# Re-timing of the projection phase: job order, and the rates and start points of the interleaved scan, index-score and top-k work

A Trainium2 kernel in Tile, reviewed for correctness before it was run.

## The reference

~~~python
import math
import jax, jax.numpy as jnp
from jax import lax
import numpy as np
D_MODEL = 1024
BATCH = 1
SEQ = 1024
DEPTH = 1
CHUNK = 64
QBLK = 128
EPS = 1e-6
NEG = -1e30
SSM_WIDTH = D_MODEL
SSM_GROUP = 16
SSM_GROUPS = SSM_WIDTH // SSM_GROUP
SSM_STATE = 64
DT_MIN = 1e-3
DT_MAX = 1e-1
N_HEADS = 8
HEAD_DIM = 128
N_KV_HEADS = 2
Q_PER_KV = N_HEADS // N_KV_HEADS
ATT_WIDTH = N_HEADS * HEAD_DIM
KV_WIDTH = N_KV_HEADS * HEAD_DIM
IDX_HEADS = 16
IDX_DIM = 64
TOPK_MAX = 256
ROPE_THETA = 500000.0
ATT_ROT = HEAD_DIM // 4
IDX_ROT = IDX_DIM // 4
FFN_HIDDEN = -(-8 * D_MODEL // (3 * 256)) * 256
SPLIT_SIZES = (SSM_WIDTH, ATT_WIDTH, KV_WIDTH, KV_WIDTH, IDX_HEADS * IDX_DIM, IDX_DIM, IDX_HEADS, D_MODEL, D_MODEL)
IN_WIDTH = SSM_WIDTH + ATT_WIDTH + 2 * KV_WIDTH + IDX_HEADS * IDX_DIM + IDX_DIM + IDX_HEADS + 2 * D_MODEL
kernel_name = 'hybrid_s5_dsa_gated_block'
def _split_points():
    pts, acc = [], 0
    for s in SPLIT_SIZES[:-1]:
        acc += s
        pts.append(acc)
    return pts
def _rmsnorm(x, g):
    xf = x.astype(jnp.float32)
    y = xf * lax.rsqrt(jnp.mean(xf * xf, axis=-1, keepdims=True) + EPS)
    return (y * g.astype(jnp.float32)).astype(x.dtype)
def _rope_partial(x, pos, rot_dim):
    half = rot_dim // 2
    inv_freq = ROPE_THETA ** (-jnp.arange(half, dtype=jnp.float32) / half)
    ang = pos.astype(jnp.float32)[:, None] * inv_freq[None, :]
    cos = jnp.cos(ang)[:, None, :]
    sin = jnp.sin(ang)[:, None, :]
    xr = x[..., :rot_dim].astype(jnp.float32)
    x1, x2 = xr[..., :half], xr[..., half:]
    rot = jnp.concatenate([x1 * cos - x2 * sin, x1 * sin + x2 * cos], axis=-1).astype(x.dtype)
    return jnp.concatenate([rot, x[..., rot_dim:]], axis=-1)
def _s5_branch(u, a_re, a_im, log_dt, b_re, b_im, c_re, c_im, d_skip, w_glu):
    bsz, L, _ = u.shape
    f32 = jnp.float32
    uf = u.astype(f32).reshape(bsz, L, SSM_GROUPS, SSM_GROUP)
    dt = jnp.exp(log_dt.astype(f32))[:, None]
    ar = a_re.astype(f32)
    ai = a_im.astype(f32)
    mag = jnp.exp(ar * dt)
    lb_re = mag * jnp.cos(ai * dt)
    lb_im = mag * jnp.sin(ai * dt)
    num_re = lb_re - 1.0
    num_im = lb_im
    den = ar * ar + ai * ai
    f_re = (num_re * ar + num_im * ai) / den
    f_im = (num_im * ar - num_re * ai) / den
    bu_re = jnp.einsum('blgc,gpc->lbgp', uf, b_re.astype(f32))
    bu_im = jnp.einsum('blgc,gpc->lbgp', uf, b_im.astype(f32))
    x_re = f_re * bu_re - f_im * bu_im
    x_im = f_re * bu_im + f_im * bu_re
    shp = (L, 1, SSM_GROUPS, SSM_STATE)
    a_s_re = jnp.broadcast_to(lb_re, shp)
    a_s_im = jnp.broadcast_to(lb_im, shp)
    def combine(e1, e2):
        a1r, a1i, b1r, b1i = e1
        a2r, a2i, b2r, b2i = e2
        return (a2r * a1r - a2i * a1i,
                a2r * a1i + a2i * a1r,
                a2r * b1r - a2i * b1i + b2r,
                a2r * b1i + a2i * b1r + b2i)
    _, _, h_re, h_im = lax.associative_scan(combine, (a_s_re, a_s_im, x_re, x_im), axis=0)
    y = (jnp.einsum('lbgp,gcp->blgc', h_re, c_re.astype(f32))
         - jnp.einsum('lbgp,gcp->blgc', h_im, c_im.astype(f32))
         + d_skip.astype(f32) * uf)
    y = jax.nn.gelu(y.reshape(bsz, L, SSM_WIDTH))
    y = y * jax.nn.sigmoid(y @ w_glu.astype(f32))
    return y.astype(u.dtype)
def _dsa_branch(q, k, v, qi, ki, wi, pos):
    bsz, L, _ = q.shape
    f32 = jnp.float32
    k_sel = min(TOPK_MAX, L // 4)
    nblk = L // QBLK
    q = _rope_partial(q.reshape(bsz, L, N_HEADS, HEAD_DIM), pos, ATT_ROT)
    k = _rope_partial(k.reshape(bsz, L, N_KV_HEADS, HEAD_DIM), pos, ATT_ROT)
    v = v.reshape(bsz, L, N_KV_HEADS, HEAD_DIM)
    qi = _rope_partial(qi.reshape(bsz, L, IDX_HEADS, IDX_DIM), pos, IDX_ROT)
    ki = _rope_partial(ki.reshape(bsz, L, 1, IDX_DIM), pos, IDX_ROT)[:, :, 0].astype(f32)
    key_chunk = pos // CHUNK
    def to_blocks(a):
        return jnp.moveaxis(a.reshape((bsz, nblk, QBLK) + a.shape[2:]), 1, 0)
    def block_fn(args):
        qb, qib, wb, qpos = args
        rel = jnp.einsum('bqhd,bsd->bqhs', qib.astype(f32), ki) * (IDX_DIM ** -0.5)
        score = jnp.einsum('bqhs,bqh->bqs', jax.nn.relu(rel), wb.astype(f32) * (IDX_HEADS ** -0.5))
        allowed = key_chunk[None, :] <= (qpos // CHUNK)[:, None]
        score = jnp.where(allowed[None], score, NEG)
        top_val, top_idx = lax.top_k(score, k_sel)
        valid = top_val > 0.5 * NEG
        kg = jax.vmap(lambda kk, ii: kk[ii])(k, top_idx)
        vg = jax.vmap(lambda vv, ii: vv[ii])(v, top_idx)
        qg = qb.reshape(bsz, QBLK, N_KV_HEADS, Q_PER_KV, HEAD_DIM)
        s = jnp.einsum('bqgrd,bqkgd->bqgrk', qg, kg).astype(f32) * (HEAD_DIM ** -0.5)
        s = jnp.where(valid[:, :, None, None, :], s, NEG)
        p = jax.nn.softmax(s, axis=-1).astype(v.dtype)
        o = jnp.einsum('bqgrk,bqkgd->bqgrd', p, vg)
        return o.reshape(bsz, QBLK, ATT_WIDTH)
    out = lax.map(block_fn, (to_blocks(q), to_blocks(qi), to_blocks(wi), pos.reshape(nblk, QBLK)))
    return jnp.moveaxis(out, 0, 1).reshape(bsz, L, ATT_WIDTH)
def setup_inputs(seed: int = 0) -> dict:
    key = jax.random.key(seed)
    ks = jax.random.split(key, 19)
    f32 = jnp.float32
    G, P, C = SSM_GROUPS, SSM_STATE, SSM_GROUP
    def nrm(k, shape, scale):
        return jax.random.normal(k, shape, f32) * scale
    x = nrm(ks[0], (BATCH, SEQ, D_MODEL), 1.0)
    norm1_g = 1.0 + nrm(ks[1], (DEPTH, D_MODEL), 0.02)
    w_in = nrm(ks[2], (DEPTH, D_MODEL, IN_WIDTH), D_MODEL ** -0.5)
    a_re = -0.5 * jnp.exp(nrm(ks[3], (DEPTH, G, P), 0.02))
    a_im = math.pi * jnp.arange(P, dtype=f32) + nrm(ks[4], (DEPTH, G, P), 0.02)
    log_dt = jax.random.uniform(ks[5], (DEPTH, G), f32, math.log(DT_MIN), math.log(DT_MAX))
    b_re = nrm(ks[6], (DEPTH, G, P, C), (2 * C) ** -0.5)
    b_im = nrm(ks[7], (DEPTH, G, P, C), (2 * C) ** -0.5)
    c_re = nrm(ks[8], (DEPTH, G, C, P), P ** -0.5)
    c_im = nrm(ks[9], (DEPTH, G, C, P), P ** -0.5)
    d_skip = nrm(ks[10], (DEPTH, G, C), 1.0)
    w_glu = nrm(ks[11], (DEPTH, SSM_WIDTH, SSM_WIDTH), SSM_WIDTH ** -0.5)
    w_branch_a = nrm(ks[12], (DEPTH, SSM_WIDTH, D_MODEL), SSM_WIDTH ** -0.5)
    w_branch_b = nrm(ks[13], (DEPTH, ATT_WIDTH, D_MODEL), ATT_WIDTH ** -0.5)
    w_out = nrm(ks[14], (DEPTH, D_MODEL, D_MODEL), D_MODEL ** -0.5)
    norm2_g = 1.0 + nrm(ks[15], (DEPTH, D_MODEL), 0.02)
    w_ffn_in = nrm(ks[16], (DEPTH, D_MODEL, 2 * FFN_HIDDEN), D_MODEL ** -0.5)
    w_ffn_out = nrm(ks[17], (DEPTH, FFN_HIDDEN, D_MODEL), FFN_HIDDEN ** -0.5)
    norm_f_g = 1.0 + nrm(ks[18], (D_MODEL,), 0.02)
    return {'x': x, 'norm1_g': norm1_g, 'w_in': w_in, 'a_re': a_re, 'a_im': a_im, 'log_dt': log_dt,
            'b_re': b_re, 'b_im': b_im, 'c_re': c_re, 'c_im': c_im, 'd_skip': d_skip, 'w_glu': w_glu,
            'w_branch_a': w_branch_a, 'w_branch_b': w_branch_b, 'w_out': w_out, 'norm2_g': norm2_g,
            'w_ffn_in': w_ffn_in, 'w_ffn_out': w_ffn_out, 'norm_f_g': norm_f_g}
def reference(x, norm1_g, w_in, a_re, a_im, log_dt, b_re, b_im, c_re, c_im, d_skip, w_glu,
              w_branch_a, w_branch_b, w_out, norm2_g, w_ffn_in, w_ffn_out, norm_f_g):
    L = x.shape[1]
    pos = jnp.arange(L, dtype=jnp.int32)
    split_pts = _split_points()
    for i in range(DEPTH):
        h = _rmsnorm(x, norm1_g[i])
        proj = h @ w_in[i]
        u, q, k, v, qi, ki, wi, ga, gb = jnp.split(proj, split_pts, axis=-1)
        ya = _s5_branch(u, a_re[i], a_im[i], log_dt[i], b_re[i], b_im[i], c_re[i], c_im[i], d_skip[i], w_glu[i])
        yb = _dsa_branch(q, k, v, qi, ki, wi, pos)
        merged = jax.nn.sigmoid(ga) * (ya @ w_branch_a[i]) + jax.nn.sigmoid(gb) * (yb @ w_branch_b[i])
        x = x + merged @ w_out[i]
        h2 = _rmsnorm(x, norm2_g[i])
        g, up = jnp.split(h2 @ w_ffn_in[i], [FFN_HIDDEN], axis=-1)
        x = x + (jax.nn.silu(g) * up) @ w_ffn_out[i]
    return _rmsnorm(x, norm_f_g)
_drawn_inputs = setup_inputs
def setup_inputs(seed=0):
    import zlib
    import numpy as np
    out = dict(_drawn_inputs(seed))
    spreads = {}
    factors = {'norm1_g': 5.656,
     'a_re': 8.0,
     'a_im': 2.877,
     'log_dt': 2.972,
     'b_re': 4.045,
     'b_im': 4.095,
     'c_re': 4.086,
     'c_im': 4.062,
     'norm2_g': 3.934,
     'norm_f_g': 2.908}
    for name, (base, spread) in spreads.items():
        noise = np.random.default_rng([zlib.crc32(name.encode()), seed]).standard_normal(out[name].shape)
        drawn = base * np.exp(spread * noise) if base else spread * noise
        out[name] = __import__('jax').numpy.asarray(drawn.astype(out[name].dtype))
    for name, factor in factors.items():
        out[name] = (out[name] * factor).astype(out[name].dtype)
    return out
~~~

## The kernel before

This version passed the check below.

Parts that the change does not touch are left out, as marked.

~~~python
import math
from contextlib import ExitStack
import concourse.bass as bass
import concourse.tile as tile
from concourse import mybir
from concourse._compat import with_exitstack
F32 = mybir.dt.float32
F32R = mybir.dt.float32r
I32 = mybir.dt.int32
BF16 = mybir.dt.bfloat16
AF = mybir.ActivationFunctionType
OP = mybir.AluOpType
AX = mybir.AxisListType
PSUM = bass.MemoryType.PSUM
P = 128
D = 1024
L = 1024
KT = 8
EPS = 1e-6
NEG = -1e30
TOPK = 256
NA = 4
QSCALE = 1.0 / math.sqrt(128.0)
TINY = 2.0 ** -126
LIM = -4.9999996974480125e+29
FFN = 2816
FT = FFN // P
T_KI, T_V, T_U, T_Q, T_QI, T_GA, T_GB, T_GLU, T_BRA, T_BRB, T_OUT, T_FFN = (
    0, 3, 5, 13, 21, 29, 37, 45, 53, 61, 69, 77)
C2A, C2B = 0.0019352436065673828, 6.357301884918343e-08
I2PH, I2PL = 0.15911865234375, 3.629074853961356e-05
BRA0 = 28
SSV = 5
GPW = 4
YJ = 28
S5R = (2, 3, 3)
RAWT = None
LATE = (3, 2, 1, 0)
FP = (6, 7)
IDXR = (2, 3, 2, 2)
TK0 = 21
BRA1 = (2,)
BRB0 = 9
PGB = 4
BRB1 = 4
@with_exitstack
def block_kernel(ctx, tc, xT, gv, wk, wfo, rope, s5s, s5b, s5c, ldt, dsk, cst, cm, out):
    nc = tc.nc
    V, S, G, PE, SP = nc.vector, nc.scalar, nc.gpsimd, nc.tensor, nc.sync
    const = ctx.enter_context(tc.tile_pool(name="const", bufs=1))
    dram = ctx.enter_context(tc.tile_pool(name="dram", bufs=1, space=bass.MemoryType.DRAM))
    wp = ctx.enter_context(tc.tile_pool(name="wp", bufs=2))
    pg = ctx.enter_context(tc.tile_pool(name="pg", bufs=PGB, space=PSUM))
    px = ctx.enter_context(tc.tile_pool(name="px", bufs=8 - PGB, space=PSUM))
    gvt = const.tile([P, 3, KT], F32, name="gvt")
    S.dma_start(out=gvt, in_=gv)
    ones = const.tile([P, 1], F32, name="ones")
    V.memset(ones, 1.0)
    warm = const.tile([P, 1], F32, name="warm")
    S.activation(warm, ones, AF.Copy)
    ident = const.tile([P, P], F32, name="ident")
    S.dma_start(out=ident, in_=cst[0])
    def dm(eng, out, in_):
        eng.dma_start(out=out.bitcast(F32), in_=in_.bitcast(F32))
    def r32(ap):
        return ap.bitcast(F32)
    n_w, wx = [0], []
    def load_w(t, kt=KT, src=None, eng=None):
        raw = wp.tile([P, KT, P], F32, tag="raw", name="raw")
        SP.dma_start(out=raw[:, :kt], in_=wk[t] if src is None else src)
        pool = wx[0] if wx and n_w[0] % 3 == 2 else wp
        n_w[0] += 1
        hi = pool.tile([P, KT, P], F32R, tag="whi", name="whi")
        lo = pool.tile([P, KT, P], F32R, tag="wlo", name="wlo")
        (eng or S.copy)(hi[:, :kt], raw[:, :kt])
        V.tensor_tensor(lo[:, :kt], raw[:, :kt], r32(hi[:, :kt]), op=OP.subtract)
        return hi, lo
    POOLW = G.tensor_copy
    def rstd_bcast(pool, ss, dst, cols, keep=None, pool2=None):
        n = (cols.stop - cols.start) // P
        pp, tag = pool2 or (px, "x")
        sm = pp.tile([P, 512], F32, tag=tag, name="ssm")
        for j in range(n):
            PE.matmul(sm[:, j:j + 1], ss[:, cols.start + j * P:cols.start + (j + 1) * P], ones,
                      start=True, stop=True)
        v = pool.tile([P, 8], F32, tag="rs_v", name="rs_v")
        r = pool.tile([P, 8], F32, tag="rs_r", name="rs_r")
        t = pool.tile([P, 8], F32, tag="rs_t", name="rs_t")
        v, r, t = v[:, :n], r[:, :n], t[:, :n]
        V.tensor_scalar(v, sm[:, :n], 1.0 / D, EPS, op0=OP.mult, op1=OP.add)
        S.activation(t, v, AF.Sqrt)
        V.reciprocal(r, t)
        V.tensor_tensor(t, r, r, op=OP.mult)
        V.tensor_tensor(t, t, v, op=OP.mult)
        V.tensor_scalar(t, t, -0.5, 1.5, op0=OP.mult, op1=OP.add)
        V.tensor_tensor(r, r, t, op=OP.mult)
        if keep:
            for o, f in keep:
                V.tensor_scalar(o, r, f, None, op0=OP.mult)
        for j0 in range(0, n, 4):
            w = min(4, n - j0)
            bc = pp.tile([P, 512], F32, tag=tag, name="bc")
            for j in range(w):
                PE.matmul(bc[:, j * P:(j + 1) * P], r[:, j0 + j:j0 + j + 1].to_broadcast([P, P]), ident,
                          start=True, stop=True)
            S.copy(dst[:, cols.start + j0 * P:cols.start + (j0 + w) * P], bc[:, :w * P])
    H0, H1 = slice(0, 512), slice(512, 1024)
    ALL = slice(0, L)
    HALVES = [H0, H1]
    off = [0]
    for i in range(2, 8):
        off.append(off[-1] + P * (i + 1))
    mp = tc.alloc_tile_pool(name="mp", bufs=1)
    sc = mp.tile([P, off[-1]], F32, name="sc")
    seg = lambda i: sc[:, off[i - 2]:off[i - 1]]
    rqi = mp.tile([P, KT], F32, name="rqi")
    rq = mp.tile([P, KT], F32, name="rq")
    nrq = mp.tile([P, KT], F32, name="nrq")
    cmz = mp.tile([P, 256], F32, name="cmz")
    V.memset(cmz[:, :P], 0.0)
    S.dma_start(out=cmz[:, P:], in_=cm)
    hp = tc.alloc_tile_pool(name="hp", bufs=1)
    h_hi = hp.tile([P, KT, L], F32R, name="h_hi")
    h_lo = hp.tile([P, KT, L], F32R, name="h_lo")
    rb = hp.tile([P, L], F32, name="rb")
    def head(first_w):
        with tc.tile_pool(name="xp", bufs=1, side="right") as xp:
            ss = [xp.tile([P, L], F32, name=f"ss{j}") for j in range(2)]
            ws = []
            for k in range(KT):
                x = (xp.tile([P, L], F32, tag="x", name="x", bufs=4) if k < 4 else
                     ep.tile([P, L], F32, tag=("eh", "el")[k % 2], name="x"))
                SP.dma_start(out=x, in_=xT[k * P:(k + 1) * P])
                if k < len(first_w):
                    ws.append(load_w(first_w[k]))
                g = gvt[:, 0, k:k + 1]
                S.activation(h_hi[:, k], x, AF.Copy, scale=g)
                V.scalar_tensor_tensor(h_lo[:, k], x, g, r32(h_hi[:, k]), op0=OP.mult, op1=OP.subtract)
                if k == 0:
                    G.tensor_tensor(ss[0], x, x, op=OP.mult)
                elif k == SSV:
                    S.activation(ss[1], x, AF.Square)
                else:
                    S.activation(x, x, AF.Square)
                    e, j = (G, 0) if k < SSV else (V, 1)
                    e.tensor_tensor(ss[j], ss[j], x, op=OP.add)
            V.tensor_tensor(ss[0], ss[0], ss[1], op=OP.add)
            rstd_bcast(xp, ss[0], rb, slice(0, L), [(rqi, 0.125), (rq, QSCALE), (nrq, -QSCALE)])
        return ws
    kscr = dram.tile([2, 2, P, L], F32R, name="kscr")
    vscr = dram.tile([2, KT, P, 256], F32R, name="vscr")
    qscr = dram.tile([KT, P, 8, 2, P], F32R, name="qscr")
    qiscr = dram.tile([2, 64, 16, 768], F32R, name="qiscr")
    gscr = dram.tile([2, KT, P, L], F32, name="gscr")
    mascr = dram.tile([KT, P, L], F32, name="mascr")
    oscr = dram.tile([2, P, 8, 512], F32R, name="oscr")
    mscr = dram.tile([KT, P, 512], F32, name="mscr")
    x2scr = dram.tile([KT, P, L], F32, name="x2scr")
    hscr = dram.tile([FT, P, L], F32, name="hscr")
    uscr = [dram.tile([8, P, P], F32, name=f"uscr{b}") for b in range(8)]
    yscr = [dram.tile([P, 8, P], F32, name=f"yscr{b}") for b in range(8)]
    ep = tc.alloc_tile_pool(name="ep", bufs=2, side="right")
    tk = tc.alloc_tile_pool(name="tk", bufs=1, side="right")
    ip = tc.alloc_tile_pool(name="ip", bufs=1, side="right")
    ki1 = ip.tile([P, L], F32R, name="ki1")
    ki2 = ip.tile([P, L], F32R, name="ki2")
    wq = ip.tile([P, 6, 16], F32, name="wq")
    def split(hi, lo, src):
        S.copy(hi, src)
        V.tensor_tensor(lo, src, r32(hi), op=OP.subtract)
    def split_rb(hi, lo, ps, c):
        t = ep.tile([P, 512], F32, tag="et", name="et")[:, :c.stop - c.start]
        V.tensor_tensor(t, ps, rb[:, c], op=OP.mult)
        S.copy(hi, t)
        V.tensor_tensor(lo, t, r32(hi), op=OP.subtract)
        return t
    def gemm(ws, act, evac, chunks=HALVES, pool=None):
        hi, lo = ws
        for c in chunks:
            n = c.stop - c.start
            full = px.tile([P, 512], F32, tag="x", name="gx") if pool else pg.tile([P, 512], F32, tag="g", name="g")
# ... lines 182 to 190 left out
    H = (h_hi, h_lo)
    def hilo(width=L):
        hi = ep.tile([P, L], F32R, tag="eh", name="eh")
        lo = ep.tile([P, L], F32R, tag="el", name="el")
        return hi[:, :width], lo[:, :width]
    def table(tag, k, c):
        t = rp.tile([P, 512], F32, tag=tag, name=tag)[:, :c.stop - c.start]
        S.dma_start(out=t, in_=rope[k, :, c])
        return t
    def job_ki(ws):
        ra = rp.tile([P, L], F32, tag="t3", name="ra")
        def evac(c, ps):
# ... lines 203 to 205 left out
            xs = rp.tile([P, 512], F32, tag="t4", name="xs")
# ... lines 207 to 221 left out
    def job_kn(j, ws, pool=None):
        hi, lo = hilo()
        pw = px.tile([P, 512], F32, tag="x", name="pw") if j == 0 else None
# ... lines 225 to 239 left out
    def rope2(x1, x2, c, s):
        n = x1.shape[1]
        t1 = rp.tile([P, 512], F32, tag="t4", name="t1")[:, :n]
        t2 = rp.tile([P, 512], F32, tag="t5", name="t2")[:, :n]
# ... lines 244 to 249 left out
    QC = [slice(256, 640), slice(640, 1024)]
    def heads_job(base, b1, b2, tab, chunks, w, t0, put):
        def jobs(b):
            xt = rp.tile([P, L], F32, tag=("t2" if b == b1 else "t3"), name="xt")[:, :w]
# ... lines 254 to 278 left out
    def job_u(b):
        o = ep.tile([P, L], F32, tag="eh", name="uo")
# ... lines 281 to 285 left out
    def job_gate(w, m):
        o = ep.tile([P, L], F32, tag="eh", name="go")
# ... lines 288 to 290 left out
    def job_v(d):
        o = ep.tile([P, L], F32, tag="eh", name="vo")
        gemm(load_w(T_V + d), H, lambda c, ps: V.tensor_tensor(o[:, c], ps, rb[:, c], op=OP.mult))
        hi, lo = hilo()
        for c in range(2):
            pv = px.tile([P, 512], F32, tag="x", name="pv")
# ... lines 297 to 307 left out
    def job_idx(h):
        st = ip.tile([P, 768], F32R, tag="st", name="st", bufs=2)
        dm(SP, st, qiscr[:, :, h].rearrange("a d t -> (a d) t"))
        for i in range(2, 8):
            for c in pieces(i):
                n = c.stop - c.start
                ps = px.tile([P, 512], F32, tag="x", name="ips")[:, :n]
# ... lines 315 to 323 left out
    scp = tc.alloc_tile_pool(name="scp", bufs=1, side="right")
    GR = 64
    wr = scp.tile([P, GR, 9], F32, name="wr")
    wi = scp.tile([P, GR, 9], F32, name="wi")
    wfr = scp.tile([P, GR, 8], F32, name="wfr")
    wfs = scp.tile([P, GR, 8], F32, name="wfs")
    r8 = scp.tile([P, GR], F32, name="r8")
    qh = scp.tile([P, GR // 2], F32, name="qh")
    ql = scp.tile([P, GR // 2], F32, name="ql")
    cvec = scp.tile([P, P], F32, name="cvec")
    hpi = scp.tile([P, 1], F32, name="hpi")
    dk = scp.tile([16, GR], F32, name="dk")
    toep = [scp.tile([P, 4, P], F32, name=f"toep{j}") for j in range(2)]
    MAGIC = 12582912.0
    TWO_PI_S = 6.2831850
    def s5_consts():
        tp = sct
        n_t = [0]
        def T():
            n_t[0] += 1
            return tp.tile([P, GR], F32, name=f"c{n_t[0]}")
# ... lines 345 to 347 left out
        MU, AD, SU = OP.mult, OP.add, OP.subtract
        ai2 = tp.tile([P, 2, GR], F32, name="ai2")
# ... lines 350 to 361 left out
        def expm1_parts(x):
            n, r, q, e = T(), T(), T(), T()
            ei = tp.tile([P, GR], I32, name=f"ei{n_t[0]}")
# ... lines 365 to 416 left out
        u1 = tp.tile([P, GR, 4], F32, name="u1")
        u2 = tp.tile([P, GR, 4], F32, name="u2")
# ... lines 419 to 441 left out
        rh = tp.tile([P, GR], F32R, name="rh")
# ... lines 443 to 458 left out
    def s5_angles(b, sp):
        MU, AD, SU = OP.mult, OP.add, OP.subtract
        gt = G.tensor_tensor
        W = [P, 4, P]
        t1, t2 = [sp.tile(W, F32, tag=t, name=t) for t in ("t1", "t2")]
        t3 = sp.tile([P, 4, 9, 16], F32, tag="m2", name="t3").rearrange("p g s c -> p (g s c)")[:, :512]
# ... lines 465 to 475 left out
    def s5_half(b, hf, sp, U, ang):
        g0 = b * 8 + hf * 4
        gs = slice(g0, g0 + 4)
        MU, AD, SU = OP.mult, OP.add, OP.subtract
        gt = G.tensor_tensor
        W = [P, 4, P]
        def T(tag, bufs=1):
            return sp.tile(W, F32, tag=tag, name=tag, bufs=bufs)
        bco = lambda t, e0, n: t[:, gs, e0:e0 + n, None].to_broadcast([P, 4, n, 16])
        bb = sp.tile([P, 2, 4, 16], F32, tag="bb", name="bb")
        cc = sp.tile([P, 2, 4, 16], F32, tag="cc", name="cc")
# ... lines 487 to 490 left out
        m2 = sp.tile([P, 4, 9, 16], F32, tag="m2", name="m2")
        bt = sp.tile([P, 4, 8, 16], F32, tag="bt", name="bt")
# ... lines 493 to 495 left out
        ct1 = sp.tile([P, 4, 9, 16], F32, tag="ct1", name="ct1", bufs=2)
# ... lines 497 to 500 left out
        pt = px.tile(W, F32, tag="x", name="s5t")
# ... lines 502 to 504 left out
        pk = px.tile(W, F32, tag="x", name="s5k")
        for g in range(4):
            PE.matmul(pk[:16, g], bt[:, g, 7], ct1[:, g, 0:8], start=True, stop=True)
        kt = sp.tile([16, 4, P], F32, tag="kt", name="kt")
        dd = sp.tile([16, 4, 16], F32, tag="dd", name="dd")
# ... lines 510 to 523 left out
        pa = px.tile(W, F32, tag="x", name="s5a")
# ... lines 525 to 539 left out
        py = px.tile(W, F32, tag="x", name="s5y")
# ... lines 541 to 543 left out
        ys = sp.tile(W, F32, tag="ys", name="ys")
# ... lines 545 to 547 left out
    def s5_batch(b, sp):
        U = sp.tile([P, 8, P], F32, tag="U", name="U", bufs=1)
# ... lines 550 to 554 left out
    def topk():
        bits = tk.tile([P, 6], I32, name="bits")
        cand = tk.tile([P, 6], I32, name="cand")
        cnt = tk.tile([P, 6], F32, name="cnt")
        thr = tk.tile([P, 6], F32, name="thr")
        msk = tk.tile([P, 6], I32, name="msk")
        lim = tk.tile([P, 6], F32, name="lim")
        junk = tk.tile([P, L], BF16, name="junk")
        junk2 = tk.tile([P, L], BF16, name="junk2")
        zero = tk.tile([P, 1], F32, name="zero")
# ... lines 565 to 604 left out
        for i in range(7, 1, -1):
            n = P * (i + 1)
            x, t = seg(i), thr[:, i - 2:i - 1]
            eq = ep.tile([P, L], F32, tag="eh", name="eq")
            pre = ep.tile([P, L], F32, tag="el", name="pre")
# ... lines 610 to 618 left out
    def job_glu(m, ya):
        def evac(c, ps):
            sg = ep.tile([P, 512], F32, tag="et", name="sg")
            t = ep.tile([P, 512], F32, tag="et", name="yt")
# ... lines 623 to 627 left out
    def gate_in(w, m, c):
        t = ep.tile([P, L], F32, tag="eh", name="gate")[:, :c.stop - c.start]
# ... lines 630 to 641 left out
    def branch_a(ya):
        nxt = load_w(T_BRA, eng=POOLW)
        for m in range(8):
            ws, gt_ = nxt, gate_in(0, m, ALL)
            for c in HALVES:
                ps = pg.tile([P, 512], F32, tag="g", name="g")
# ... lines 648 to 652 left out
    def branch_b(ob, c, put):
        nxt = load_w(T_BRB)
        for m in range(8):
            ws, gt_ = nxt, gate_in(1, m, c)
            ma = ep.tile([P, L], F32, tag="el", name="ma")[:, :512]
# ... lines 658 to 660 left out
            ps = pg.tile([P, 512], F32, tag="g", name="g")
# ... lines 662 to 665 left out
    def scores(i, g, kk, at, pr):
        nk = P * (i + 1)
        q = at.tile([P, 4, 2, P], F32R, tag="q", name="q", bufs=2)
        dm(SP, q, qscr[i, :, 4 * g:4 * g + 4])
        mask = cmz[:, P * (1 - i):] if i < 2 else seg(i)
        mx = at.tile([P, 4, 4], F32, tag="mx", name="mx", bufs=2)
        for h in range(4):
            p = at.tile([P, L], F32, tag="p", name="p", bufs=8)
            pc = pieces(i)
            for n, c in enumerate(pc):
                ps = px.tile([P, 512], F32, tag="x", name="sps")[:, :c.stop - c.start]
# ... lines 677 to 679 left out
                V.tensor_tensor_reduce(p[:, c], ps, mask[:, c], scale=1.0,
                                       scalar=(-3e38 if n == 0 else mx[:, h, n - 1:n]),
                                       op0=OP.add, op1=OP.max, accum_out=mx[:, h, n:n + 1])
            n = len(pc)
            V.tensor_scalar(mx[:, h, 2:3], mx[:, h, n - 1:n], nrq[:, i:i + 1], None, op0=OP.mult)
            S.activation(p[:, :nk], p[:, :nk], AF.Exp, bias=mx[:, h, 2:3], scale=rq[:, i:i + 1],
# ... lines 686 to 691 left out
            pr.append(p)
            yield
    n_fl = [0]
    def weighted(i, g, vv, at, pr, ob):
        def flip(kb):
            pt = pg.tile([P, 512], F32, tag="g", name="pt")
            for h in range(4):
                PE.transpose(pt[:, h * P:(h + 1) * P], pr[h][:, kb * P:(kb + 1) * P], ident)
            n_fl[0] += 1
            th, tl = ([at.tile([P, 512], F32R, tag=t, name=t, bufs=2) for t in ("th", "tl")] if n_fl[0] % 3 else
                      [ep.tile([P, 512], F32R, tag="et", name=t) for t in ("th", "tl")])
            split(th, tl, pt)
            return th, tl
        fl = [flip(kb) for kb in range(min(2, i + 1))]
        po = pg.tile([P, 512], F32, tag="g", name="po")
        for kb in range(i + 1):
            if kb + 2 <= i:
                fl.append(flip(kb + 2))
            th, tl = fl.pop(0)
            PE.matmul(po, vv[g][0][:, kb], th, start=(kb == 0), stop=False)
            PE.matmul(po, vv[g][1][:, kb], th, start=False, stop=False)
            PE.matmul(po, vv[g][0][:, kb], tl, start=False, stop=(kb == i))
            yield
        ov = po.rearrange("p (h t) -> p h t", h=4)
        if ob is None:
            sb = ep.tile([P, L], F32R, tag="el", name="sb")
            sh, sl = sb[:, :512], sb[:, 512:]
            split(sh, sl, po)
            for part, t in ((0, sh), (1, sl)):
                dm(SP, oscr[part, :, 4 * g:4 * g + 4, (i - 4) * P:(i - 3) * P],
                   t.rearrange("p (h t) -> p h t", h=4))
        else:
            split(ob[0][:, 4 * g:4 * g + 4, i * P:(i + 1) * P], ob[1][:, 4 * g:4 * g + 4, i * P:(i + 1) * P], ov)
    def attention(units, kk, vv, at, ob):
        prs = [[] for _ in units]
        yield from scores(*units[0], kk, at, prs[0])
        for n, (i, g) in enumerate(units):
            nx = scores(*units[n + 1], kk, at, prs[n + 1]) if n + 1 < len(units) else iter(())
            done = 0
            for kb, _ in enumerate(weighted(i, g, vv, at, prs[n], ob)):
                while done < 4 * (kb + 1) / (i + 1):
                    next(nx, None)
                    done += 1
                yield
    def job_out(m, c, mg, xg, ss):
        xt = ep.tile([P, L], F32, tag="eh", name="xt")[:, :512]
        SP.dma_start(out=xt, in_=xT[m * P:(m + 1) * P, c])
        ps = pg.tile([P, 512], F32, tag="g", name="g")
        drain(ksteps(load_w(T_OUT + m), mg, slice(0, 512), ps))
        t = ep.tile([P, 512], F32, tag="et", name="nt")
        V.scalar_tensor_tensor(t, ps, 0.5, xt, op0=OP.mult, op1=OP.add)
        SP.dma_start(out=x2scr[m, :, c], in_=t)
        add_sq(t, ss[:, c], m == 0)
        S.activation(xg[:, m, c], t, AF.Copy, scale=gvt[:, 1, m:m + 1])
    def add_sq(x, ss, first, eng=None):
        if first:
            S.activation(ss, x, AF.Square)
        else:
            sq = ep.tile([P, L], F32, tag="el", name="sq")[:, :x.shape[1]]
            S.activation(sq, x, AF.Square)
            (eng or V).tensor_tensor(ss, ss, sq, op=OP.add)
    def hl(t, k, n=1):
        return t[:, k] if n == 1 else t[:, k:k + n].rearrange("p a b -> p (a b)")
    def ffn_pair(j, B, ft, sm, first, hook=None):
        ra, rw = [wp.tile([P, KT, P], F32, tag="raw", name="raw") if first or t == RAWT else
                  ft.tile([P, KT, P], F32, tag=t, name=t, bufs=2) for t in ("ra", "rw")]
        SP.dma_start(out=ra, in_=wk[T_FFN + j])
        SP.dma_start(out=rw, in_=wk[T_FFN + FT + j])
        a11, a12, a21, a22 = ra[:, :4], ra[:, 4:], rw[:, :4], rw[:, 4:]
        s1, s2, s3, s4 = [sm.tile([P, 4, P], F32, tag=f"s{q}", name=f"s{q}") for q in range(1, 5)]
        G.tensor_tensor(s1, a21, a22, op=OP.add)
        G.tensor_tensor(s2, s1, a11, op=OP.subtract)
        G.tensor_tensor(s3, a11, a21, op=OP.subtract)
        G.tensor_tensor(s4, a12, s2, op=OP.subtract)
        state = {"n": 0}
        def mul(a, b):
            n = state["n"]
            if n % 2 == 0:
                state["w"] = (wp.tile([P, KT, P], F32R, tag="whi", name="whi"),
                              wp.tile([P, KT, P], F32R, tag="wlo", name="wlo"))
            state["n"] += 1
            hi, lo = [t[:, 4 * (n % 2):4 * (n % 2) + 4] for t in state["w"]]
            split(hi, lo, a)
            ps = (px, pg)[n % 2].tile([P, 512], F32, tag="xg"[n % 2], name="pm")
            for k in range(4):
                PE.matmul(ps, hi[:, k], b[:, k], start=(k == 0), stop=False)
                PE.matmul(ps, hi[:, k], b[:, 4 + k], start=False, stop=False)
                PE.matmul(ps, lo[:, k], b[:, k], start=False, stop=(k == 3))
            return ps
        def T(tag):
            return ft.tile([P, 512], F32, tag=tag, name=tag, bufs=2)
        def add(o, a, b):
            V.tensor_tensor(o, a, b, op=OP.add)
            return o
        gate = ep.tile([P, L], F32, tag="eh", name="gate")
        hid = ep.tile([P, L], F32, tag="el", name="hid")
        m1 = T("m1")
        S.copy(m1, mul(a11, B["b11"]))
        u2 = add(T("u2"), mul(s2, B["t2"]), m1)
        u3 = add(T("u3"), mul(s3, B["t3"]), u2)
        m5 = mul(s1, B["t1"])
        u4 = add(T("u4"), m5, u2)
        add(hid[:, H1], m5, u3)
        add(gate[:, H1], mul(s4, B["b22"]), u4)
        if hook:
            hook()
        add(gate[:, H0], mul(a12, B["b21"]), m1)
        add(hid[:, H0], mul(a22, B["t4"]), u3)
        for c in (H1, H0):
            G.tensor_tensor(gate[:, c], gate[:, c], rb2[:, c], op=OP.mult)
            S.activation(gate[:, c], gate[:, c], AF.Silu)
            G.tensor_tensor(gate[:, c], gate[:, c], rb2[:, c], op=OP.mult)
            V.tensor_tensor(hid[:, c], hid[:, c], gate[:, c], op=OP.mult)
        SP.dma_start(out=hscr[j], in_=hid)
    def drain(it):
        for _ in it:
            pass
    w0, w1 = head([T_KI, T_KI + 1])
    sct = tc.alloc_tile_pool(name="sct", bufs=1, side="right")
    rp = tc.alloc_tile_pool(name="rp", bufs=1, side="right")
    job_ki(w0)
    job_kn(0, w1)
    job_kn(1, load_w(T_KI + 2), px)
    job_u(0)
    qi = heads_job(T_QI, 0, 4, 4, QC, 768, 256, put_qi)
    qq = heads_job(T_Q, 0, 1, 2, HALVES, L, 0, put_q)
    for j in qi[:2] + qq[:2]:
        j()
    rp.release()
    s5_consts()
    sct.release()
    wx.append(tc.alloc_tile_pool(name="wx", bufs=1, side="right"))
    sp = tc.alloc_tile_pool(name="sp", bufs=1, side="right")
    U_ = [lambda b=b: job_u(b) for b in range(8)]
    q_ = qq[2:]
    main = qi[2:6] + U_[1:2] + qi[6:] + U_[2:3] + q_[:2] + U_[3:4] + q_[2:4] + U_[4:5] + q_[4:]
    gates = [lambda w=w, m=m: job_gate(w, m) for w in range(2) for m in range(8)]
    vs = [lambda d=d: job_v(d) for d in range(2)]
    main += U_[5:6] + vs[:1] + gates[:2] + U_[6:7] + vs[1:] + gates[2:4] + U_[7:] + gates[4:]
    def chain(*gs):
        for g in gs:
            yield from g
    s5 = chain(*[s5_batch(b, sp) for b in range(8)])
    idx = chain(*[job_idx(h) for h in range(16)])
    tkg = topk()
    G.memset(sc, 0.0)
    for i in range(2, 8):
        G.tensor_tensor(seg(i)[:, i * P:], seg(i)[:, i * P:], cmz[:, P:], op=OP.add)
    def gelu_in():
        for b in range(8):
            yl = ep.tile([P, 8, P], F32, tag="eh", name="yl")
            yg = ep.tile([P, P, 8], F32, tag="el", name="yg")
            SP.dma_start(out=yl, in_=yscr[b].rearrange("(s co) g c -> (co g) s c", s=8))
            S.activation(yg.rearrange("p c s -> p s c"), yl, AF.Gelu_apprx_tanh)
            split(y_hi[:, b], y_lo[:, b], yg.rearrange("p c s -> p (c s)"))
            yield
    yp = None
    for j, f in enumerate(main):
        steps_ = [s5] * (S5R[j % len(S5R)] if j >= 2 else 0)
        steps_ += [idx] * (IDXR[j % len(IDXR)] if j >= 7 else 0)
        steps_ += [tkg] * (1 + j % 2 if j >= TK0 else 0)
        first, second = steps_[::2], steps_[1::2]
        between[:] = [lambda: [next(g, None) for g in first]]
        f()
        between.clear()
        for g in second:
            next(g, None)
        if j == YJ:
            drain(s5)
            drain(idx)
            sp.release()
            wx.pop().release()
            scp.release()
            ip.release()
            yp = tc.alloc_tile_pool(name="yp", bufs=1, side="right")
            y_hi = yp.tile([P, KT, L], F32R, name="y_hi")
            y_lo = yp.tile([P, KT, L], F32R, name="y_lo")
            gel = gelu_in()
        if j > YJ:
            next(gel, None)
    drain(gel)
    hp.release()
    yap = tc.alloc_tile_pool(name="yap", bufs=1)
    ya = (yap.tile([P, KT, L], F32R, name="ya_hi"), yap.tile([P, KT, L], F32R, name="ya_lo"))
    for m in range(8):
        job_glu(m, ya)
        next(tkg, None)
        next(tkg, None)
    drain(tkg)
    yp.release()
    tk.release()
    at = tc.alloc_tile_pool(name="at", bufs=1, side="right")
    for t_ in ("th", "tl"):
        at.tile([P, 512], F32R, tag=t_, name=t_, bufs=2)
    kk = [[at.tile([P, L], F32R, name=f"kk{g}{part}") for part in range(2)] for g in range(2)]
    vv = [[at.tile([P, KT, P], F32R, name=f"vv{g}{part}") for part in range(2)] for g in range(2)]
    bra = branch_a(ya)
    for _ in range(BRA0):
        next(bra, None)
    early = attention([(i, g) for i in (7, 6, 5, 4) for g in range(2)], kk, vv, at, None)
    def load_kv(g, t, scr):
        for part in range(2):
            dm(SP, t[g][part], scr(part))
    load_kv(0, kk, lambda part: kscr[part, 0])
    next(early)
    load_kv(0, vv, lambda part: vscr[part, :, :, :P].rearrange("k p d -> p k d"))
    load_kv(1, kk, lambda part: kscr[part, 1])
    load_kv(1, vv, lambda part: vscr[part, :, :, P:].rearrange("k p d -> p k d"))
    for n, _ in enumerate(early):
        for _ in range(BRA1[n % len(BRA1)]):
            next(bra, None)
    drain(bra)
    yap.release()
    op_ = tc.alloc_tile_pool(name="op", bufs=1)
    ob = (op_.tile([P, 8, L], F32R, name="o_hi"), op_.tile([P, 8, L], F32R, name="o_lo"))
    for h in range(0, 8, 4):
        for part in range(2):
            dm(SP, ob[part][:, h:h + 4, 512:], oscr[part, :, h:h + 4])
    brb = branch_b(ob, H1, lambda m, t: SP.dma_start(out=mscr[m], in_=t))
    for n, _ in enumerate(attention([(i, g) for i in LATE for g in range(2)], kk, vv, at, ob)):
        if n >= BRB0:
            for _ in range(BRB1):
                next(brb, None)
    drain(brb)
    at.release()
    mbp = tc.alloc_tile_pool(name="mbp", bufs=1, side="right")
    map_ = tc.alloc_tile_pool(name="map", bufs=1, side="right")
    def slot(key):
        return pools[key[:-1]].tile([P, KT, 512], F32R, tag="q" + key[-1], name=key)
    pools = {"mb": mbp, "ma": map_}
    mgB = (slot("mb0"), slot("mb1"))
    for m in range(8):
        t = ep.tile([P, 512], F32, tag="et", name="mt")
        SP.dma_start(out=t, in_=mscr[m])
        split(mgB[0][:, m], mgB[1][:, m], t)
    mgA = (slot("ma0"), slot("ma1"))
    drain(branch_b(ob, H0, lambda m, t: split(mgA[0][:, m], mgA[1][:, m], t)))
    op_.release()
    mp.release()
    xp2 = tc.alloc_tile_pool(name="xp2", bufs=1)
    ss = xp2.tile([P, L], F32, name="ss2")
    rb2 = xp2.tile([P, L], F32, name="rb2")
    cbp = pools["c"] = tc.alloc_tile_pool(name="cbp", bufs=1)
    sm = tc.alloc_tile_pool(name="sm", bufs=1)
    xgp = tc.alloc_tile_pool(name="xgp", bufs=1)
    xg = xgp.tile([P, KT, L], F32, name="xg")
    B = {"b22": slot("c0"), "t3": slot("c1"), "t2": slot("c2")}
    def put(key, k, x):
        split(B[key][:, k], B[key][:, 4 + k], x)
    for m in range(8):
        job_out(m, H1, mgB, xg, ss)
        if m >= 4:
            k = m - 4
            put("b22", k, xg[:, m, H1])
            G.tensor_tensor(xg[:, k, H0], xg[:, m, H1], xg[:, k, H1], op=OP.subtract)
            put("t3", k, xg[:, k, H0])
    rstd_bcast(ep, ss, rb2, H1)
    B["b11"], B["t1"] = slot("mb0"), slot("mb1")
    for k in range(4):
        job_out(k, H0, mgA, xg, ss)
        put("b11", k, xg[:, k, H0])
        G.tensor_tensor(xg[:, k, H1], xg[:, k, H1], xg[:, k, H0], op=OP.subtract)
        put("t1", k, xg[:, k, H1])
        G.tensor_tensor(xg[:, k, H1], xg[:, 4 + k, H1], xg[:, k, H1], op=OP.subtract)
        put("t2", k, xg[:, k, H1])
    for m in range(4, 8):
        job_out(m, H0, mgA, xg, ss)
    B["b21"], B["t4"] = slot("ma0"), slot("ma1")
    for k in range(4):
        x = xg[:, 4 + k, H0]
        put("b21", k, x)
        V.tensor_tensor(x, x, xg[:, k, H1], op=OP.subtract)
        put("t4", k, x)
    xgp.release()
    ft = tc.alloc_tile_pool(name="ft", bufs=1)
    for j in range(FT):
        ffn_pair(j, B, ft, sm, j == 0, None if j else lambda: rstd_bcast(ep, ss, rb2, H0))
    KP, HM = 5, (slice(0, 512), slice(512, 1024))
    K1, K2, KT0 = 0, 2 * KP, 4 * KP
    RS = [r32(slot(key)) for key in ("mb0", "c2", "c1", "mb1", "c0")]
    map_.release()
    mq = tc.alloc_tile_pool(name="mq", bufs=1, side="right")
    ss0 = mq.tile([P, KT, 512], F32, tag="s0", name="s0")
    ss1, raw3 = [mq.tile([P, 2, 512], F32, tag=t, name=t) for t in ("s1", "raw3")]
    bh3, bl3 = [mq.tile([P, 2, 512], F32R, name=t) for t in ("bh3", "bl3")]
    def unit(blk, kp):
        u = KP * blk + kp
        return RS[u // 4][:, 2 * (u % 4):2 * (u % 4) + 2]
    b11, b21, b12, b22 = [[unit(q, kp) for kp in range(KP)] for q in range(4)]
    sa = [ss0[:, 2 * kp:2 * kp + 2] if kp < 4 else ss1 for kp in range(KP)]
    queues = {"load": [], "dve": []}
    def paced(ins, queue):
        q = queues[queue]
        if q:
            tc.add_manual_dep(ins.ins, q[-1].ins.name,
                              mybir.DependencyInfo(mybir.DependencyClass.NoSync, mybir.DependencyReason.DATA),
# ... lines 988 to 998 left out
    def raw_w(k0, kp, mh):
        t = (raw3 if n_raw[0] % 3 == 2 else
             two(wp.tile([P, KT, P], F32, tag="raw", name="raw")))
# ... lines 1002 to 1004 left out
    def rings():
# ... lines 1006 to 1008 left out
        a = [two(pool.tile([P, KT, P], F32R, tag=t, name=t)) for t in ("whi", "wlo")]
        if n < 2:
            b = [two(ft.tile([P, KT, P], F32R, tag=t, name=t, bufs=2)) for t in ("ra", "rw")]
        elif n % 3 == 1:
            b = [bh3, bl3]
        else:
            b = [ep.tile([P, L], F32R, tag=t, name=t).rearrange("p (a b) -> p a b", a=2) for t in ("eh", "el")]
# ... lines 1016 to 1018 left out
    AD, SU = OP.add, OP.subtract
# ... lines 1020 to 1048 left out
    def bank(x):
        return [(px if x else pg).tile([P, 512], F32, tag="gx"[x], name="pm") for _ in range(4)]
# ... lines 1051 to 1061 left out
    ORDER = (2, 1, 5, 6, 3, 7, 4)
    steps = [(p, kp) for p in ORDER for kp in range(KP)]
    ready, wz, x2 = [], [], []
    def ahead(n):
        while len(ready) < min(n, len(steps)):
            ready.append(prep(*steps[len(ready)]))
    def fetch(n):
        if n < KP:
# ... lines 1070 to 1091 left out
    def tail_in(q):
        if q == 0:
            tact.append(slot("c0"))
            twt.append(mq.tile([P, KT, 512], F32R, tag="s0", name="tw"))
        raw = (wp.tile([P, KT, P], F32, tag="raw", name="raw") if q % 2 else
               mq.tile([P, 2, 512], F32, tag="s1", name="traw")).rearrange("p a b -> p (a b)")
# ... lines 1098 to 1101 left out
    def fout(c, m):
        ps = pg.tile([P, 512], F32, tag="g", name="g")[:, :c.stop - c.start]
# ... lines 1104 to 1112 left out
    def finish(c):
        if not nt or c is HB[0]:
            nt.append(r32(slot(("mb1", "mb0")[len(nt)])))
        o = nt[0] if c is H1 else nt[1][:, :, c]
        for k in range(KT):
# ... lines 1118 to 1126 left out
    HB = (slice(0, 256), slice(256, 512))
# ... lines 1128 to 1137 left out
    xr = tc.alloc_tile_pool(name="xr", bufs=1)
    x2 += [xr.tile([P, L], F32, name=f"x2_{m}") for m in range(8)]
    wz.append(tc.alloc_tile_pool(name="wz", bufs=1))
    for t_ in ("whi", "wlo"):
        wz[0].tile([P, KT, P], F32R, tag=t_, name=t_)
    X1 = bank(1)
    Y = None
    pend = []
    for n, (p, kp) in enumerate(steps):
        if kp == 0:
            if p in (2, 5):
                Y = bank(0)
# ... lines 1150 to 1184 left out
_COLS = {"u": 0, "q": 1024, "k": 2048, "v": 2304, "qi": 2560, "ki": 3584, "wi": 3648, "ga": 3664, "gb": 4688}
def lay_out(inputs):
# ... lines 1187 to 1190 left out
    C = _COLS
# ... lines 1192 to 1200 left out
    cols += [C["q"] + h * 128 + d for d in range(128) for h in range(8)]
    cols += [C["qi"] + h * 64 + d for d in ki_order for h in range(16)]
    cols += list(range(C["ga"], C["ga"] + 1024)) + list(range(C["gb"], C["gb"] + 1024))
    pu = np.array(perm_u)
# ... lines 1205 to 1241 left out
def kernel(**inputs):
# ... lines 1243 to 1247 left out
    aps = [nc.dram_tensor("in_" + n, v.shape, mybir.dt.from_np(v.dtype), kind="ExternalInput").ap()
           for n, v in arrays.items()]
    o = nc.dram_tensor("out_yT", (D, L), F32, kind="ExternalOutput").ap()
# ... lines 1251 to 1255 left out
~~~

## The change

The change rebalances the long projection phase, in which the jobs of `main` are interleaved with steps of the S5 scan, the index scores and the top-k search. The `job_u` jobs move earlier so that the scan can run at a flat three steps per job and end sooner, which lets `YJ` fall from 28 to 26 and gives the gelu loading more jobs to hide under. Index scoring becomes a flat two steps per job from job 8, and the top-k search starts at job 23 with two steps per job.

~~~diff
--- before.py
+++ after.py
@@ -31,15 +31,15 @@
 I2PH, I2PL = 0.15911865234375, 3.629074853961356e-05
 BRA0 = 28
 SSV = 5
 GPW = 4
-YJ = 28
-S5R = (2, 3, 3)
+YJ = 26
+S5R = (3,)
 RAWT = None
 LATE = (3, 2, 1, 0)
 FP = (6, 7)
-IDXR = (2, 3, 2, 2)
-TK0 = 21
+IDXR = (2,)
+TK0 = 23
 BRA1 = (2,)
 BRB0 = 9
 PGB = 4
 BRB1 = 4
@@ -823,12 +823,13 @@
     wx.append(tc.alloc_tile_pool(name="wx", bufs=1, side="right"))
     sp = tc.alloc_tile_pool(name="sp", bufs=1, side="right")
     U_ = [lambda b=b: job_u(b) for b in range(8)]
     q_ = qq[2:]
-    main = qi[2:6] + U_[1:2] + qi[6:] + U_[2:3] + q_[:2] + U_[3:4] + q_[2:4] + U_[4:5] + q_[4:]
+    main = qi[2:6] + U_[1:2] + qi[6:7] + U_[2:3] + qi[7:] + q_[:1] + U_[3:4] + q_[1:3] + U_[4:5] + q_[3:4] + U_[5:6]
+    main += q_[4:]
     gates = [lambda w=w, m=m: job_gate(w, m) for w in range(2) for m in range(8)]
     vs = [lambda d=d: job_v(d) for d in range(2)]
-    main += U_[5:6] + vs[:1] + gates[:2] + U_[6:7] + vs[1:] + gates[2:4] + U_[7:] + gates[4:]
+    main += U_[6:7] + vs[:1] + gates[:1] + U_[7:] + vs[1:] + gates[1:]
     def chain(*gs):
         for g in gs:
             yield from g
     s5 = chain(*[s5_batch(b, sp) for b in range(8)])
@@ -847,10 +848,10 @@
             yield
     yp = None
     for j, f in enumerate(main):
         steps_ = [s5] * (S5R[j % len(S5R)] if j >= 2 else 0)
-        steps_ += [idx] * (IDXR[j % len(IDXR)] if j >= 7 else 0)
-        steps_ += [tkg] * (1 + j % 2 if j >= TK0 else 0)
+        steps_ += [idx] * (IDXR[j % len(IDXR)] if j >= 8 else 0)
+        steps_ += [tkg] * (2 if j >= TK0 else 0)
         first, second = steps_[::2], steps_[1::2]
         between[:] = [lambda: [next(g, None) for g in first]]
         f()
         between.clear()
~~~

## The check

The check is the build for the chip, then a run in the instruction-level simulator with its race detector on. The run must end, and the outputs must be finite and agree with the reference within bounds. The ways it can end:

A. it passes
B. a data race: two accesses to the same memory (SBUF, PSUM or DRAM) that nothing orders, a PSUM bank conflict among them
C. a semaphore race: a wait that different increments can meet, or an increment or clear that is not ordered with a wait and can change what the wait sees
D. deadlock or hang: instructions wait on each other for ever, whether the build finds the cycle, the simulator stops, or the run times out
E. NaN or inf turns up in an output or on the way
F. wrong values: finite, but they differ from the reference by more than the check allows
G. a read of memory that was never written or still holds another tile's data, or an access out of bounds
H. the build refuses the kernel: no space, an operand or instruction that the hardware rules do not allow, or a check of the builder such as low-precision accumulation
I. the chip stops the program with an error

## The review, before the run

The change moves only the order in which code is issued. Tile accesses are ordered by dependencies tracked in program order, so a bad reorder would give a read of old or missing data rather than an unordered access. The question is whether each producer is still issued before its consumer.

**Job positions after the change.** qi2..5 are j=0-3, U1 is 4, qi6 is 5, U2 is 6, qi7 is 7. U3 is 9, U4 is 12, U5 is 14, U6 is 17, U7 is 20. v0 and v1 are 18 and 21, and the gates fill 19 and 22-36. There are still 37 jobs, and every slice is covered once (`qi[6:7]`, `qi[7:]`, `q_[:1]`, `q_[1:3]`, `q_[3:4]`, `q_[4:]`). Safe.

**uscr into `s5_batch`.** Three steps run per job from j=2, and two of them fall inside the job (`first = steps_[::2]`). By the middle of U1..U7 the counts are 8, 14, 23, 32, 38, 47 and 56. Batch b must not have started, so a batch needs at least 8 steps. The old schedule reached 60 by the middle of U7, and it passed, so a batch has at least 9. Safe. Nine per batch gives 72, which matches 75 steps by j=26, and `drain(s5)` covers any remainder.

**qiscr into `job_idx`.** qi7 is issued at j=7 and scoring now starts at `j >= 8`. Safe.

**YJ = 26.** After j=26 only gates remain, and ten jobs follow for eight `gelu_in` steps. The releases of `sp`, `wx`, `scp` and `ip` keep their stack order and follow both drains. `U_`, v and q jobs are all finished. Safe.

**PSUM banks and slots.** No tile, tag, buffer count or matmul flag changes. Jobs hold `eh` and `el` across the interleaved steps as before. A slot deadlock is unlikely.

**sc: `job_idx` writes it, `topk` reads it.** This is the place to trust least. Heads are the outer loop of the scoring, so no column of a segment is final until head 15 has been added. `topk` must not count before that, and no `drain(idx)` stands in front of its first step. Only the counts protect it.

The lines holding the yields of `job_idx` are left out, but the old constants bound them. Old steps issued before j=21 were 2 (j=7) + 27 (j=8..19) + 2 (j=20) = 31. At j=21 the list was s5×2, idx×3, tkg×2, so `first` was [s5, idx, idx, tkg]. The first top-k step therefore followed 33 index steps. Sixteen heads at two steps make 32, which fits that tuning closely.

The new count is two steps for each of j=8..22, which is 30. At j=23 the list is s5, s5, s5, idx, idx, tkg, tkg. `first` takes entries 0, 2, 4 and 6: s5, s5, idx, tkg. `second` takes s5, idx, tkg. The first top-k step thus runs after 31 index steps, and the 32nd is issued only in `second`. The whole job does reach 32, but the split puts a top-k step ahead of the last score step.

If the total is 32, the first threshold decision counts scores that lack head 15 in the later segments. Nothing revisits that bit. Rows whose count lies near 256 can settle on the wrong side of the first candidate and keep too few or too many keys. Gains of 5.656 on the first norm make the attention logits large, so the softmax is sharp and one lost or added key can replace a head's output. The values stay finite because `sc` is zeroed and masked first. The write after the read is ordered, so the race detector has nothing to report.

The remaining doubt is hidden code. If scoring has 31 or fewer steps, or the first top-k step only initialises tiles, the schedule holds. The closeness of 16 jobs × 2 to `TK0 = 23` argues against the first escape. The tolerance might also absorb a few rows, though the hi/lo splitting throughout suggests a tight bound.

**Numerics elsewhere.** No arithmetic is touched.

Chances: A 34%, B 2%, C 1%, D 4%, E 1%, F 53%, G 3%, H 2%, I 0%.

Forecast: F.

## The result

The version gave wrong values.

~~~text
output 0 (1, 1024, 1024): relative error 8.833e-02 (under 2e-2 is asked for); farthest at (0, 1016, 518): 10.050411224365234 for -0.3166169226169586
~~~

## Why

**The fault.** The index scores and the top-k search share `sc`, and only step counts decide which is issued first. Three changed lines set those counts: `IDXR = (2,)`, `if j >= 8` and `TK0 = 23`.

`idx = chain(*[job_idx(h) for h in range(16)])` makes the heads the outer loop, so a segment is complete only after head 15 has been added to it. `drain(idx)` stands at `j == YJ`, after the search has begun, so it does not protect the first search steps.

**The counts.** These assume that `between` fires once per job.

- Before: jobs 7 to 20 issue 2 + 27 + 2 = 31 index steps. At job 21, `first` is s5, idx, idx, tkg. The first search step follows 33 index steps.
- After: jobs 8 to 22 issue 15 × 2 = 30. At job 23 the list is s5×3, idx×2, tkg×2. `steps_[::2]` takes s5, s5, idx, tkg, so the first search step follows 31. The 32nd index step waits in `second`.

Two steps for each of 16 heads would make 32. In that case, if the first search step already counts, it counts scores that still lack part of head 15. `job_idx` walks `for i in range(2, 8)`, so the missing part would be in the later segments. A wrong threshold selects wrong keys, and the attention output is finite but wrong.

**Fit with the message.** The farthest value is at token 1016, which lies in the last segment (tokens 896 to 1023). `G.memset(sc, 0.0)` and the mask additions initialise `sc`, so an early read is finite. The later score write is ordered after the read in program order, so there is no race. A scan batch that ran before its `job_u` would instead read a `uscr` tile that was never written, which is not what was reported.

**Repair.** None is shown. The smallest that the counts support is `TK0 = 25` (not run). The search steps would then follow 35, 36, 37 and 38 index steps, and the rest would come after `drain(idx)`. The passing version had 33, 34, 36 and 37, then 38 or more, so every search step sees at least as much scoring as it did there. `TK0 = 24` (not run) restores 33 and 34 for the first two steps, which is enough if scoring has at most 33 steps. A `drain(idx)` in front of the first `tkg` step (not run) would tie the order to completion instead of to a count. The drain would move the read after the write whatever the total is, and the two constants would do so if the total is no larger than their counts; each would then cure the fault and not hide it.

**Lines not involved.** The new order of `main` keeps every producer ahead of its consumer by the counts. `YJ = 26` still drains `s5` and `idx` before the releases. `S5R = (3,)` does not matter either: with two s5 steps the split would also give 31.

**Not settled.** The yields of `job_idx`, the body of `topk` and the place where `between` is called are left out. The total of 32 is therefore inferred, as is a count made in the first search step, and no run isolates one constant.

## On a chip

The fault would do the same harm on a chip: the search is issued ahead of the last score addition, and the synchronisation keeps that wrong order, so wrong keys would be selected without any error. This rests on the issue order as counted and inferred above; no chip run is shown.

## The review in hindsight

The review forecast F and named this cause. The deciding step was to expand `steps_[::2]` at the first search job: "The first top-k step thus runs after 31 index steps, and the 32nd is issued only in `second`." Counting whole jobs would have given 32 and closed the suspicion wrongly. Setting the result against the 33 of the passing version showed that the first search step had lost two index steps in front of it, even with the yields of `job_idx` left out.

Two statements were firmer than the printed code allows. "Nothing revisits that bit" describes a search whose body is left out. All the step counts also take `between` to fire once per job, which the review did not say. One check was available for that: under this reading the old `S5R` gives exactly 72 scan steps by job 28, the old `YJ`, which agrees with eight batches of nine steps.

## What to carry to other kernels

When generators are interleaved by rates and start indices, those constants can be the only thing that puts a producer before its consumer. After any re-timing, count the producer's steps issued before the consumer's first step, down to the order inside one trip, and compare with the version that passed. A buffer that is initialised and then accumulated in place can give finite wrong values and no reported race when it is read too early, so a drain in front of the first consumer step is safer than a tuned constant.
